# Start of the block: first RMS-norm statistics moved to the Scalar engine, and the first weight unit's operands handed over and multiplied in finer steps

A Trainium2 kernel in raw Bass, reviewed for correctness before it was run.

## The reference

~~~python
import jax, jax.numpy as jnp
from jax import lax
import numpy as np
D_MODEL = 2048
BATCH = 1
SEQ = 256
DEPTH = 1
CHUNK = 64
Q_BLOCK = 128
MIX_WIDTH = D_MODEL
EPS = 1e-6
MLA_HEADS = 8
MLA_Q_LORA = 512
MLA_KV_LORA = 256
MLA_NOPE = 128
MLA_ROPE = 64
MLA_V = 128
ROPE_BASE = 10000.0
SB_HEADS = 8
SB_DIM = 64
FOX_HEADS = 8
FOX_DIM = 64
IN_SIZES = (MLA_Q_LORA, MLA_KV_LORA, MLA_ROPE, 3 * SB_HEADS * SB_DIM, 3 * FOX_HEADS * FOX_DIM, FOX_HEADS)
IN_WIDTH = MLA_Q_LORA + MLA_KV_LORA + MLA_ROPE + 3 * SB_HEADS * SB_DIM + 3 * FOX_HEADS * FOX_DIM + FOX_HEADS
OUT_SIZES = (MLA_HEADS * MLA_V, SB_HEADS * SB_DIM, FOX_HEADS * FOX_DIM)
D_FF = 4 * D_MODEL
kernel_name = 'hybrid_mla_stickbreak_fox_block'
def rms_norm(x, g):
    xf = x.astype(jnp.float32)
    y = xf * lax.rsqrt(jnp.mean(xf * xf, axis=-1, keepdims=True) + EPS)
    return (y * g.astype(jnp.float32)).astype(x.dtype)
def split_sizes(p, sizes):
    idx, acc = [], 0
    for s in sizes[:-1]:
        acc += s
        idx.append(acc)
    return jnp.split(p, idx, axis=-1)
def rope_tables(seq_len, dim):
    pos = jnp.arange(seq_len, dtype=jnp.float32)
    inv = ROPE_BASE ** (-jnp.arange(0, dim, 2, dtype=jnp.float32) / dim)
    ang = pos[:, None] * inv[None, :]
    return jnp.cos(ang), jnp.sin(ang)
def apply_rope(x, cos, sin):
    x1, x2 = jnp.split(x.astype(jnp.float32), 2, axis=-1)
    return jnp.concatenate([x1 * cos - x2 * sin, x2 * cos + x1 * sin], axis=-1).astype(x.dtype)
def head_rms_norm(o, g):
    B, S, H, d = o.shape
    return rms_norm(o, g.reshape(H, d)).reshape(B, S, H * d)
def mla_attention(q_nope, q_rope, k_nope, k_rope, v):
    S = q_nope.shape[1]
    scale = (MLA_NOPE + MLA_ROPE) ** -0.5
    outs = []
    for i in range(S // Q_BLOCK):
        q0, q1 = i * Q_BLOCK, (i + 1) * Q_BLOCK
        s = (jnp.einsum('bqhd,bkhd->bhqk', q_nope[:, q0:q1], k_nope[:, :q1])
             + jnp.einsum('bqhd,bkd->bhqk', q_rope[:, q0:q1], k_rope[:, :q1])).astype(jnp.float32) * scale
        t_pos = jnp.arange(q0, q1)[:, None]
        s_pos = jnp.arange(q1)[None, :]
        allowed = s_pos < (t_pos // CHUNK + 1) * CHUNK
        p = jax.nn.softmax(jnp.where(allowed, s, -jnp.inf), axis=-1)
        outs.append(jnp.einsum('bhqk,bkhd->bqhd', p.astype(v.dtype), v[:, :q1]))
    return jnp.concatenate(outs, axis=1)
def stick_breaking_attention(q, k, v):
    S, d = q.shape[1], q.shape[3]
    scale = d ** -0.5
    outs = []
    for i in range(S // Q_BLOCK):
        q0, q1 = i * Q_BLOCK, (i + 1) * Q_BLOCK
        z = jnp.einsum('bqhd,bkhd->bhqk', q[:, q0:q1], k[:, :q1]).astype(jnp.float32) * scale
        t_pos = jnp.arange(q0, q1)[:, None]
        s_pos = jnp.arange(q1)[None, :]
        strict = s_pos < t_pos
        log_keep = jnp.where(strict, jax.nn.log_sigmoid(-z), 0.0)
        log_stick = lax.cumsum(log_keep, axis=3, reverse=True) - log_keep
        a = jnp.where(strict, jnp.exp(jax.nn.log_sigmoid(z) + log_stick), 0.0)
        outs.append(jnp.einsum('bhqk,bkhd->bqhd', a.astype(v.dtype), v[:, :q1]))
    return jnp.concatenate(outs, axis=1)
def forgetting_attention(q, k, v, log_f):
    S, d = q.shape[1], q.shape[3]
    scale = d ** -0.5
    F = jnp.swapaxes(jnp.cumsum(log_f, axis=1), 1, 2)
    outs = []
    for i in range(S // Q_BLOCK):
        q0, q1 = i * Q_BLOCK, (i + 1) * Q_BLOCK
        s = jnp.einsum('bqhd,bkhd->bhqk', q[:, q0:q1], k[:, :q1]).astype(jnp.float32) * scale
        s = s + F[:, :, q0:q1, None] - F[:, :, None, :q1]
        t_pos = jnp.arange(q0, q1)[:, None]
        s_pos = jnp.arange(q1)[None, :]
        p = jax.nn.softmax(jnp.where(s_pos <= t_pos, s, -jnp.inf), axis=-1)
        outs.append(jnp.einsum('bhqk,bkhd->bqhd', p.astype(v.dtype), v[:, :q1]))
    return jnp.concatenate(outs, axis=1)
def setup_inputs(seed: int = 0) -> dict:
    key = jax.random.key(seed)
    ks = jax.random.split(key, 20)
    n = jax.random.normal
    f32 = jnp.float32
    L, D = DEPTH, D_MODEL
    return {
        'x': n(ks[0], (BATCH, SEQ, D), f32),
        'c': n(ks[1], (BATCH, D), f32),
        'w_ada': n(ks[2], (L, D, 6 * D), f32) * (0.5 * D ** -0.5),
        'b_ada': n(ks[3], (L, 6 * D), f32) * 0.01,
        'norm_mix': 1.0 + 0.02 * n(ks[4], (L, D), f32),
        'w_in': n(ks[5], (L, D, IN_WIDTH), f32) * D ** -0.5,
        'q_norm': 1.0 + 0.02 * n(ks[6], (L, MLA_Q_LORA), f32),
        'w_uq': n(ks[7], (L, MLA_Q_LORA, MLA_HEADS * (MLA_NOPE + MLA_ROPE)), f32) * MLA_Q_LORA ** -0.5,
        'kv_norm': 1.0 + 0.02 * n(ks[8], (L, MLA_KV_LORA), f32),
        'w_ukv': n(ks[9], (L, MLA_KV_LORA, MLA_HEADS * (MLA_NOPE + MLA_V)), f32) * MLA_KV_LORA ** -0.5,
        'b_forget': 0.1 * n(ks[10], (L, FOX_HEADS), f32),
        'out_norm': 1.0 + 0.02 * n(ks[11], (L, MIX_WIDTH), f32),
        'w_out': n(ks[12], (L, MIX_WIDTH, D), f32) * MIX_WIDTH ** -0.5,
        'norm_ffn': 1.0 + 0.02 * n(ks[13], (L, D), f32),
        'w_ff1': n(ks[14], (L, D, D_FF), f32) * D ** -0.5,
        'w_ff2': n(ks[15], (L, D_FF, D), f32) * D_FF ** -0.5,
        'final_norm': 1.0 + 0.02 * n(ks[16], (D,), f32),
    }
def reference(x, c, w_ada, b_ada, norm_mix, w_in, q_norm, w_uq, kv_norm, w_ukv, b_forget,
              out_norm, w_out, norm_ffn, w_ff1, w_ff2, final_norm):
    B, S, _ = x.shape
    cos, sin = rope_tables(S, MLA_ROPE)
    c_act = jax.nn.silu(c)
    for l in range(DEPTH):
        mod = c_act @ w_ada[l] + b_ada[l]
        sh_a, sc_a, g_a, sh_m, sc_m, g_m = [m[:, None, :] for m in jnp.split(mod, 6, axis=-1)]
        h = rms_norm(x, norm_mix[l]) * (1.0 + sc_a) + sh_a
        p = h @ w_in[l]
        p_cq, p_ckv, p_kr, p_sb, p_fox, p_f = split_sizes(p, IN_SIZES)
        q = (rms_norm(p_cq, q_norm[l]) @ w_uq[l]).reshape(B, S, MLA_HEADS, MLA_NOPE + MLA_ROPE)
        kv = (rms_norm(p_ckv, kv_norm[l]) @ w_ukv[l]).reshape(B, S, MLA_HEADS, MLA_NOPE + MLA_V)
        q_nope = q[..., :MLA_NOPE]
        q_rope = apply_rope(q[..., MLA_NOPE:], cos[None, :, None, :], sin[None, :, None, :])
        k_nope, v_mla = kv[..., :MLA_NOPE], kv[..., MLA_NOPE:]
        k_rope = apply_rope(p_kr, cos[None], sin[None])
        o_mla = mla_attention(q_nope, q_rope, k_nope, k_rope, v_mla)
        q_sb, k_sb, v_sb = [t.reshape(B, S, SB_HEADS, SB_DIM) for t in jnp.split(p_sb, 3, axis=-1)]
        o_sb = stick_breaking_attention(q_sb, k_sb, v_sb)
        q_fx, k_fx, v_fx = [t.reshape(B, S, FOX_HEADS, FOX_DIM) for t in jnp.split(p_fox, 3, axis=-1)]
        log_f = jax.nn.log_sigmoid((p_f + b_forget[l]).astype(jnp.float32))
        o_fx = forgetting_attention(q_fx, k_fx, v_fx, log_f)
        g_mla, g_sb, g_fx = split_sizes(out_norm[l], OUT_SIZES)
        o = jnp.concatenate([head_rms_norm(o_mla, g_mla), head_rms_norm(o_sb, g_sb),
                             head_rms_norm(o_fx, g_fx)], axis=-1)
        x = x + g_a * (o @ w_out[l])
        h = rms_norm(x, norm_ffn[l]) * (1.0 + sc_m) + sh_m
        x = x + g_m * (jnp.square(jax.nn.relu(h @ w_ff1[l])) @ w_ff2[l])
    return rms_norm(x, final_norm)
_drawn_inputs = setup_inputs
def setup_inputs(seed=0):
    import zlib
    import numpy as np
    out = dict(_drawn_inputs(seed))
    spreads = {}
    factors = {'b_ada': 2.997,
     'norm_mix': 8.0,
     'q_norm': 8.0,
     'kv_norm': 8.0,
     'b_forget': 8.0,
     'out_norm': 21.845,
     'norm_ffn': 16.76,
     'final_norm': 24.563}
    for name, (base, spread) in spreads.items():
        noise = np.random.default_rng([zlib.crc32(name.encode()), seed]).standard_normal(out[name].shape)
        drawn = base * np.exp(spread * noise) if base else spread * noise
        out[name] = __import__('jax').numpy.asarray(drawn.astype(out[name].dtype))
    for name, factor in factors.items():
        out[name] = (out[name] * factor).astype(out[name].dtype)
    return out
~~~

## The kernel before

This version passed the check below.

Parts that the change does not touch are left out, as marked.

~~~python
from contextlib import ExitStack
import numpy as np
import concourse.bass as bass
from concourse import mybir
P = 128
D, S, FF = 2048, 256, 8192
EPS = 1e-6
KT = D // P
H, QL, KVL, NOPE, ROPE, VD = 8, 512, 256, 128, 64, 128
DH = 64
CHUNK, ROPE_BASE = 64, 10000.0
MASKED = -1e30
BW = 512
UK = 2
UC = UK * BW
RING = 4
LOADS = 7
LAG = RING
U_IN = 8 * (KT // UK)
U_UQ, U_UKV = 3 * (QL // P // UK), 4 * (KVL // P // UK)
U_LAT = U_UQ + U_UKV
LAT_ENDS = [1, 3, 5, 6, 7, 8, 9]
U_OUT = (D // BW) * (KT // UK)
HALF = FF // 2 // P
U_FF1 = (FF // 2 // BW) * (KT // UK)
U_FF2 = (D // BW) * (HALF // UK)
B_LAT = U_IN
B_OUT = B_LAT + U_LAT
B_FF = B_OUT + U_OUT
UNITS = B_FF + 2 * (U_FF1 + U_FF2)
ADA = 4
SH_A, SC_A, G_A, SH_M, SC_M, G_M = range(6)
PARTS = (1, 1, 2, 2, 2)
PART_AT = (0, 1, 2, 4, 6, 8)
BLOCKS = 8
V_BLOCKS = (4, 7)
A_GA, A_SHM, A_SCM, A_GM, A_END = 32, 64, 96, 128, 160
WHOLE = 4
A_EARLY = 18
A_X, A_OUT = A_GA + A_EARLY, A_GA + A_EARLY + 48
# ... lines 41 to 56 left out
ADA_STOPS = ((4, 5, 6, 7, 8, 8, 9, 10, 11), (11, 12, 12, 13, 13, 14, 15, 16, 16),
             (16, 17, 18, 20, 21, 22, 24, 24, 24), (24, 25, 26, 28, 29, 30, 32, 34, 36),
             (36, 38, 40, 42, 44, 45, 46, 48, 50))
AHEAD_FIRST = (4, 4, 4, 5, 6, 6, 7, 8, 8)
PAIR_AT = (0, 9, 17, 19, 30, 34, 46, 50)
LOW_AT = (-1, 9, 17, 18, 30, 34, 46, 50)
def ada_ahead(u):
    if u < 9:
        return AHEAD_FIRST[u]
    if u < 17:
        return u
    return min(A_GA, 16 + (u - 16) // 2) if u < 52 else u - 20
USE_XS = 0
USE_IN = 1
USE_LST = 37
USE_OUT = 42
USE_FFN = 46
USE_FF1A, USE_FF2A, USE_FF1B, USE_FF2B, USE_END = 47, 55, 59, 67, 71
READY_XS, READY_ROT, READY_FFN, READY_END = 1, 2, 3, 4
R_MIX, R_CQ, R_CKV, R_O, R_FFN = 0, 8, 10, 11, 19
C_C, C_B, C_MIX, C_FFN, C_OUT, C_FIN, C_QN, C_KVN, C_BF, C_ONE, C_ID = np.cumsum(
    [0, D // P, 6 * KT, KT, KT, KT, KT, QL // P, KVL // P, 1, P]).tolist()
C_END = C_ID + P
K_ROT, K_COS, K_SIN, K_TRI, K_NEG, K_SEL, K_BF = np.cumsum([0, P, S, S, P, P, H]).tolist()
K_END = K_BF + 4 * P // 2
F32, F32R, BF16 = mybir.dt.float32, mybir.dt.float32r, mybir.dt.bfloat16
ALU, ACT, AX = mybir.AluOpType, mybir.ActivationFunctionType, mybir.AxisListType
SOFT, HEADS = 2 * H, 3 * H
AT_SB, AT_FX, AT_ML = 0, H, 2 * H
LAT_OF = ((0, 1), (2, 3), (4, 5), (6,), (7,), (8,), (9,))
TURN_LAG, WEIGH_LAG = 2, 3
STEPS = H + SOFT + WEIGH_LAG
OUT_BLOCK = (0, 0, 1, 1, 0, 0, 1, 1, 0, 0, 0, 0, 1, 1, 1, 1) + 8 * (2,) + 8 * (3,)
OUT_K = (0, 1, 0, 1, 2, 3, 2, 3, 4, 5, 6, 7, 4, 5, 6, 7) + 2 * tuple(range(8))
OUT_ENDS = (12, 16, 24, 32)
def ada_at(t):
    if t < H:
        return range(A_X + 7 * t // 2, A_X + 7 * (t + 1) // 2)
    at = lambda i: A_X + 28 + 20 * min(15, i) // 15
    return range(at(t - H), at(t - H + 1))
TAIL_SB, TAIL_PS = 4, 3
A_BACK = A_OUT + TAIL_SB
A_LOOP = A_BACK + TAIL_PS
# ... lines 100 to 104 left out
T_CQ, T_CKV, T_KR, T_F = 0, 4, 6, 7
def hybrid_block(nc, xt_in, cols_in, consts_in, w_whole, w_ada, weights, out):
    ctx = ExitStack()
    with ctx:
        def sb(name, shape, dt=F32, at=ctx):
            return at.enter_context(nc.sbuf_tensor(name, shape, dt))
        def sem(name):
            return ctx.enter_context(nc.semaphore(name))
# ... lines 113 to 176 left out
        probs = [scratch(tmp)[:, i * 384:i * 384 + 384] for i in range(2)]
        ps = [ctx.enter_context(nc.psum_tensor(f"ps{i}", [P, 4, 512], F32)) for i in range(2)]
        ld_cols, ld_const, ld_out = sem("ld_cols"), sem("ld_const"), sem("ld_out")
        ld_x = [sem(f"ld_x{i}") for i in range(4)]
        raw_full = [sem(f"raw_full{i}") for i in range(LOADS)]
        whole_full = [sem(f"whole_full{i}") for i in range(WHOLE)]
        ada_full = [sem(f"ada_full{i}") for i in range(ADA)]
        hi_done = sem("hi_done")
        lo_pool, lo_vec = sem("lo_pool"), sem("lo_vec")
        unit_used = sem("unit_used")
        psum_ready = sem("psum_ready")
        psum_free = sem("psum_free")
        ada_done = sem("ada_done")
        silu_step = sem("silu_step")
        c_spread, c_kept = sem("c_spread"), sem("c_kept")
        xn_first, xn_rest = sem("xn_first"), sem("xn_rest")
        t_done = sem("t_done")
        lat_summed = sem("lat_summed")
        one_added = sem("one_added")
        gain_ready = sem("gain_ready")
        zeroed = sem("zeroed")
        x_new = sem("x_new")
        x_gained = sem("x_gained")
        sq_done = sem("sq_done")
        ssq_done = sem("ssq_done")
        mean_done, root_done, rstd_ready = sem("mean_done"), sem("root_done"), sem("rstd_ready")
        t_ready = sem("t_ready")
        op_hi, op_lo = sem("op_hi"), sem("op_lo")
        relu_done, relu2, squared = sem("relu_done"), sem("relu2"), sem("squared")
        act_hi, act_lo = sem("act_hi"), sem("act_lo")
        part_done = sem("part_done")
# ... lines 208 to 230 left out
        block = ctx.enter_context(nc.Block())
        def split(use):
            if USE_OUT <= use < USE_FFN:
                return (ps[1][:, 2:4, :], ps[0][:, 2:4, :])[(use - USE_OUT) % 2]
            if use < USE_OUT:
                return ps[0][:, 2 * (use % 2):2 * (use % 2) + 2, :]
            return ps[use % 2][:, 0:2, :]
        def quarters(banks):
            return banks.rearrange("p b (h t) -> p (b h) t", h=2)
        def set_of(use):
            return quarters(split(use))
        latents = ps[0][:, 0:2, :]
        def in_use(p, b):
            return USE_IN + 8 * p + b + (1 if USE_IN + 8 * p + b >= USE_LST else 0)
        def mix_lo(eng, j):
            eng.wait_ge(op_hi, j + 1)
            eng.tensor_tensor(hT[:, 2 * j:2 * j + 2, 1, :], tmp[:, 2 * (j % 2):2 * (j % 2) + 2, :],
                              hT[:, 2 * j:2 * j + 2, 0, :].bitcast(F32), ALU.subtract).then_inc(op_lo, 1)
        def lo_ready(u):
            return (lo_pool, u + 1) if u < B_FF else (lo_vec, u - B_FF + 1)
        crep_all = ps[1][:, :, :].rearrange("p b n -> p (b n)")
        crep_ps = [crep_all[:, h * D // 2:(h + 1) * D // 2] for h in range(2)]
        def part_dest(b):
# ... lines 254 to 258 left out
            return qk[:, at:at + 4, :]
        def part_psum(b, use):
            return split(use) if b in V_BLOCKS else set_of(use)
        def ada_in_part(p, b):
# ... lines 263 to 289 left out
        def _(sp):
            def load_unit(u):
                slot = u % LOADS
                if u >= LOADS:
                    sp.wait_ge(*lo_ready(u - LOADS))
                sp.dma_start(raw[:, slot, :, :].rearrange("p k n -> p (k n)"),
                             weights[u, :, :]).then_inc(raw_full[slot], 16)
            def load_ada(a):
                if a >= WHOLE:
                    sp.wait_ge(ada_done, ada_before(a) + 1)
                sp.dma_start(ada_room(a), w_whole[a, :, :] if a < A_GA else w_ada[a - A_GA, :, :])\
                    .then_inc(ada_landed(a), 16)
            sp.dma_start(cols[:, :], cols_in).then_inc(ld_cols, 16)
            load_ada(0)
            for b in range(4):
# ... lines 305 to 340 left out
        def _(sc):
            def hi(u):
                sc.wait_ge(raw_full[u % LOADS], 16 * (u // LOADS + 1))
                if u >= RING:
                    sc.wait_ge(unit_used, u - RING + 1)
                sc.activation(w_hi[:, u % RING, :, :], raw[:, u % LOADS, :, :], ACT.Copy).then_inc(hi_done, 1)
            def square(blocks, it, blk, added):
                sc.wait_ge(x_new, 4 * blocks + 8 * it)
# ... lines 349 to 351 left out
            def final_gain(n, blk):
                sc.wait_ge(sq_done, 14 + n)
                for k in range(blk, blk + 4):
                    ins = sc.activation(xT[:, k, :], xT[:, k, :], ACT.Copy, scale=cols[:, C_FIN + k:C_FIN + k + 1])
                ins.then_inc(x_gained, 1)
            def square_tiles(blocks, added):
                sc.wait_ge(ssq_done, added)
                for n in range(4):
                    sc.wait_ge(x_new, 4 * blocks - 3 + n)
                    sc.activation(sq[:, n, :], xT[:, KT - 4 + n, :], ACT.Square).then_inc(sq_done, 1)
            def rough(n, halves=1):
                sc.wait_ge(mean_done, n)
                sc.activation(y0[:, 0:halves, :], rstd[:, 0:halves, :], ACT.Ln).then_inc(ln_step, 1)
                sc.wait_ge(ln_step, n)
                sc.activation(y0[:, 0:halves, :], y0[:, 0:halves, :], ACT.Exp, scale=-0.5).then_inc(root_done, 1)
            def mix_operand(j):
                sc.wait_ge(gain_ready, j + 1)
                sc.wait_ge(*((xn_first, j + 1) if j < 2 else (xn_rest, j // 2)))
                if j >= 2:
                    sc.wait_ge(op_lo, j - 1)
                else:
                    sc.wait_ge(psum_ready, READY_XS)
                for k in range(2):
                    ins = sc.activation(tmp[:, 2 * (j % 2) + k, :], xn[:, 2 * j + k, :], ACT.Identity,
                                        bias=mod[:, SH_A, 2 * j + k:2 * j + k + 1],
                                        scale=gain[:, 2 * j + k:2 * j + k + 1])
                ins.then_inc(t_done, 1)
                sc.wait_ge(t_done, j + 1)
                sc.activation(hT[:, 2 * j:2 * j + 2, 0, :], tmp[:, 2 * (j % 2):2 * (j % 2) + 2, :],
                              ACT.Copy).then_inc(op_hi, 1)
            def operand_hi(n, dst, bias):
                sc.wait_ge(t_ready, scaled(n) + 1)
                t = tmp[:, 2 * (n % 2):2 * (n % 2) + 2, :]
                if bias is None:
                    sc.activation(dst[:, :, 0, :], t, ACT.Copy).then_inc(op_hi, 1)
                else:
                    sc.activation(dst[:, 0, 0, :], t[:, 0, :], ACT.Identity, bias=bias[:, 0:1])
                    sc.activation(dst[:, 1, 0, :], t[:, 1, :], ACT.Identity, bias=bias[:, 1:2]).then_inc(op_hi, 1)
            sc.preload_act_table_set("natural_log_exp_and_others")
            sc.wait_ge(ld_cols, 16)
            sc.activation(c_act[:, :], cols[:, C_C:C_C + KT], ACT.Exp, scale=-1.0).then_inc(silu_step, 1)
            for b in range(4):
                sc.wait_ge(ld_x[b], 16)
                sc.activation(squares[b][:, :, :], xT[:, 4 * b:4 * b + 4, :], ACT.Square).then_inc(sq_done, 1)
            rough(1)
            hi(0)
            mix_operand(0)
            for u in range(1, RING):
                hi(u)
            u = RING
            for p, n in enumerate(PARTS):
                for b in range(BLOCKS):
                    for _ in range(n):
                        hi(u)
                        u += 1
                    if p == 0:
                        sc.wait_ge(unit_used, b + 1)
                        sc.activation(part_dest(b), part_psum(b, in_use(0, b)), ACT.Copy).then_inc(part_done, 1)
                        sc.wait_ge(part_done, b + 1)
                        sc.sem_inc(psum_free, 1)
                    if u in PAIR_AT:
                        mix_operand(PAIR_AT.index(u))
# ... lines 414 to 419 left out
                    elif b == 4:
                        sc.wait_ge(forget_step, 1)
                        sc.activation(fl, fx, ACT.Abs).then_inc(forget_step, 1)
                        sc.wait_ge(forget_step, 2)
                        sc.activation(fl, fl, ACT.Exp, scale=-1.0).then_inc(forget_step, 1)
                        sc.wait_ge(forget_step, 3)
                        sc.activation(fl, fl, ACT.Ln, bias=cols[0:H, C_ONE:C_ONE + 1]).then_inc(forget_step, 1)
                        sc.wait_ge(part_done, 8 * p + 3)
                        sc.activation(qk[:, 0:4, :], qk[:, 0:4, :], ACT.Copy, scale=DH ** -0.5).then_inc(q_scaled, 1)
                        rough(2, halves=2)
                    elif b == 5:
# ... lines 431 to 433 left out
                        sc.activation(o_tok[DH:P, 0, 0:4 * S], qk[DH:P, 4:8, :].rearrange("p a b -> p (a b)"),
                                      ACT.Copy).then_inc(k_copied, 1)
                    elif b == 6:
                        operand_hi(R_CQ + 2, lat[:, 4:6, :, :], None)
                    elif b == 7:
                        sc.wait_ge(part_done, 8 * p + 6)
                        sc.activation(qk[:, 8:12, :], qk[:, 8:12, :], ACT.Copy, scale=DH ** -0.5).then_inc(q_scaled, 1)
                        sc.wait_ge(part_done, 8 * p + 7)
                        sc.activation(o_tok[DH:P, 1, 0:4 * S], qk[DH:P, 12:16, :].rearrange("p a b -> p (a b)"),
                                      ACT.Copy).then_inc(k_copied, 1)
            dests = [q_nope[:, 0:4, :], q_nope[:, 4:8, :], rope_raw[:, :, :], k_nope[:, 0:4, :],
                     k_nope[:, 4:8, :], v_mla[:, :, 0:BW], v_mla[:, :, BW:2 * BW]]
            def read_latent(n):
                sc.wait_ge(unit_used, B_LAT + LAT_OF[n][-1] + 1)
                src = latents if n >= 5 else quarters(latents)
                sc.activation(dests[n], src, ACT.Copy, scale=(NOPE + ROPE) ** -0.5 if n < 3 else 1.0)\
                    .then_inc(latent_read, 1)
            def soft_parts(i):
# ... lines 452 to 456 left out
                sc.wait_ge(abs_done, i + 1)
                sc.activation(e, e, ACT.Exp, scale=-1.0).then_inc(exp_done, 1)
                sc.wait_ge(exp_done, i + 1)
                sc.activation(e, e, ACT.Ln, bias=cols[:, C_ONE:C_ONE + 1]).then_inc(ln_done, 1)
            def stick_probs(i):
                sc.wait_ge(sums_done, i + 1)
                if i >= 2:
                    sc.wait_ge(out_ready, i - 1)
                sc.activation(pt[:, i % 2, :], z_bank(i)[:, 0:3 * P], ACT.Exp).then_inc(stick_ready, 1)
            def soft_probs(j):
                p, at, s = probs[j % 2], soft_place(j), score_bank(j)
# ... lines 468 to 470 left out
                if j == 0:
                    sc.wait_ge(psum_ready, READY_ROT)
                    sc.wait_ge(rope_term, 1)
                sc.activation(p[:, 0:P], s[:, 0:P], ACT.Exp, bias=mx[:, j, 0:1], accum_out=row[:, 0, at:at + 1])
                sc.activation(p[:, P:3 * P], s[:, P:3 * P], ACT.Exp, bias=mx[:, j, 1:2],
                              accum_out=row[:, 1, at:at + 1]).then_inc(probs_ready, 1)
            def copy_pt(j):
                sc.wait_ge(probs_turned, j + 1)
                sc.wait_ge(out_ready, H - 1 + j)
                sc.activation(pt[:, j % 2, :], score_bank(j)[:, 0:3 * P], ACT.Copy).then_inc(probs_copied, 1)
            def square_outputs(n):
                sc.wait_ge(out_read, (2, 4, 6, 8)[n])
# ... lines 483 to 537 left out
            sc.wait_ge(c_kept, 1)
            sc.activation(crep_ps[0], c_rep[:, 0:D // 2], ACT.Copy).then_inc(c_back, 1)
            hi(B_OUT + LAG + 2)
            head_rough(2, AT_ML, H)
# ... lines 542 to 568 left out
            for half in range(2):
                base = B_FF + half * (U_FF1 + U_FF2)
                use1 = (USE_FF1A, USE_FF1B)[half]
                for it in range(4):
                    for b in range(2):
                        for j in range(8):
                            hi(base + LAG + 16 * it + 8 * b + j)
                        sc.wait_ge(unit_used, base + 8 * b + 8 + 16 * it)
                        sc.wait_ge(squared, 8 * half + b + 2 * it)
                        sc.activation(tmp[:, :, :], set_of(use1 + b + 2 * it), ACT.Relu).then_inc(relu_done, 1)
                        sc.wait_ge(relu2, 8 * half + b + 1 + 2 * it)
                        sc.activation(act[:, 4 * b + 8 * it:4 * b + 8 * it + 4, 0, :], tmp2[:, :, :],
                                      ACT.Copy).then_inc(act_hi, 1)
                def down(it, last=False):
                    for b in range(2):
# ... lines 584 to 598 left out
        @block.gpsimd
        def _(gp):
            def add_squares(n):
                gp.wait_ge(sq_done, n)
                gp.tensor_tensor(ssq[:, :, :], ssq[:, :, :], sq[:, :, :], ALU.add).then_inc(ssq_done, 1)
            def lo(u):
                slot = u % RING
                gp.wait_ge(hi_done, u + 1)
                gp.tensor_tensor(w_lo[:, slot, :, :], raw[:, u % LOADS, :, :], w_hi[:, slot, :, :].bitcast(F32),
                                 ALU.subtract).then_inc(lo_pool, 1)
            gp.memset(pT[:, 0, :], 1.0).then_inc(warm_ready, 1)
            y, t, r = y0[:, 0, :], tmp2[:, 0, :], rstd[:, 0, :]
            gp.wait_ge(root_done, 1)
            gp.tensor_tensor(t, y, y, ALU.mult).then_inc(first_newton, 1)
            gp.wait_ge(first_newton, 1)
            gp.tensor_tensor(t, t, r, ALU.mult).then_inc(first_newton, 1)
            gp.wait_ge(first_newton, 2)
            gp.tensor_scalar(t, t, -0.5, 1.5, ALU.mult, ALU.add).then_inc(first_newton, 1)
            gp.wait_ge(first_newton, 3)
            gp.tensor_tensor(r, t, y, ALU.mult).then_inc(rstd_ready, 1)
            gp.wait_ge(rstd_ready, 1)
            for k in range(2):
                gp.tensor_tensor(xn[:, 2 * k:2 * k + 2, :], xT[:, 2 * k:2 * k + 2, :],
                                 rstd[:, 0, :].unsqueeze(1).to_broadcast([P, 2, S]), ALU.mult).then_inc(xn_first, 1)
            for u in range(U_IN + 4):
                if u in LOW_AT:
                    gp.wait_ge(op_lo, LOW_AT.index(u))
                    mix_lo(gp, LOW_AT.index(u))
                if u == U_IN - 1:
                    gp.wait_ge(lo_pool, u)
                    gp.wait_ge(k_copied, 1)
# ... lines 630 to 634 left out
            gp.wait_ge(lo_pool, U_IN + 4)
            gp.wait_ge(unit_used, U_IN)
            gp.memset(foxA[:, :], 0.0).then_inc(fox_filled, 1)
            gp.memset(foxG[:, :], 0.0).then_inc(fox_filled, 1)
# ... lines 639 to 649 left out
            for v in range(4, 10):
# ... lines 651 to 658 left out
                if v == 7:
                    gp.wait_ge(lo_pool, B_LAT + v + 1)
                    gp.wait_ge(rope_done, 1)
                    gp.wait_ge(op_lo, R_CKV + 1)
                    for n in range(2):
                        r = DH * n
# ... lines 665 to 700 left out
        def _(ve):
            def lo(u):
                slot = u % RING
                ve.wait_ge(hi_done, u + 1)
                ve.tensor_tensor(w_lo[:, slot, :, :], raw[:, u % LOADS, :, :], w_hi[:, slot, :, :].bitcast(F32),
                                 ALU.subtract).then_inc(lo_vec, 1)
# ... lines 707 to 742 left out
            def make_gain(g, c, k0, n, last):
                ve.wait_ge(ada_done, last + 1)
                ve.tensor_tensor(gain[:, k0:k0 + n], mod[:, g, k0:k0 + n], cols[:, c + k0:c + k0 + n],
                                 ALU.mult).then_inc(gain_ready, 1)
            def slot_of(n):
                return tmp[:, 2 * (n % 2):2 * (n % 2) + 2, :]
            def scaled_pair(n, src, g, half):
                if n >= 2:
                    ve.wait_ge(op_lo, n - 1)
                for k in range(2):
                    ins = ve.scalar_tensor_tensor(out=slot_of(n)[:, k, :], in0=src[:, k, :], scalar=g[:, k:k + 1],
                                                  in1=rstd[:, half, :], op0=ALU.mult, op1=ALU.mult)
                ins.then_inc(t_ready, 1)
            def operand_lo(n, dst, bias):
                ve.wait_ge(op_hi, n + 1)
                if bias is None:
                    ve.tensor_tensor(dst[:, :, 1, :], slot_of(n), dst[:, :, 0, :].bitcast(F32),
                                     ALU.subtract).then_inc(op_lo, 1)
                else:
                    for k in range(2):
                        ins = ve.scalar_tensor_tensor(out=dst[:, k, 1, :], in0=slot_of(n)[:, k, :],
                                                      scalar=bias[:, k:k + 1], in1=dst[:, k, 0, :].bitcast(F32),
                                                      op0=ALU.add, op1=ALU.subtract)
                    ins.then_inc(op_lo, 1)
            def norm_t(r0, j):
                scaled_pair(r0 + j, xT[:, 2 * j:2 * j + 2, :], gain[:, 2 * j:2 * j + 2], 0)
            def norm_lo(r0, shift, j):
                operand_lo(r0 + j, hT[:, 2 * j:2 * j + 2, :, :], mod[:, shift, 2 * j:2 * j + 2])
            def add_block(p, b):
                use, dst = in_use(p, b), part_dest(b)
                if p == 1 and b == 0:
                    ve.wait_ge(psum_free, USE_IN + 9)
                ve.wait_ge(part_done, 8 if p == 1 else 8 * (p - 1) + b + 1)
                ve.wait_ge(unit_used, 8 * PART_AT[p] + PARTS[p] * (b + 1))
                ve.tensor_tensor(dst, dst, part_psum(b, use), ALU.add).then_inc(part_done, 1)
                ve.wait_ge(part_done, 8 * p + b + 1)
                ve.sem_inc(psum_free, 1)
            def gate_block(use, used, step, blocks, blk, g, it):
                ve.wait_ge(unit_used, used + step * it)
                for n in range(4):
                    x = xT[:, blk + n, :]
# ... lines 784 to 797 left out
            ve.wait_ge(silu_step, 3)
            ve.tensor_tensor(c_act[:, :], cols[:, C_C:C_C + KT], den, ALU.mult).then_inc(silu_step, 1)
            ve.wait_ge(one_added, 2)
            def mix_gain(j):
                ve.wait_ge(ada_done, 4 * j + 4)
                for k in range(2 * j, 2 * j + 2):
                    ins = ve.tensor_scalar(gain[:, k:k + 1], mod[:, SC_A, k:k + 1],
                                           cols[:, C_MIX + k:C_MIX + k + 1], None, ALU.mult)
                ins.then_inc(gain_ready, 1)
            def latent_means():
                banks = split(USE_LST)
                ve.wait_ge(lat_summed, 2)
                ve.wait_ge(xn_first, 2)
                for k, n_feat in enumerate((QL, KVL)):
                    ins = ve.tensor_scalar(rstd[:, k, :], banks[:, 0, k * S:(k + 1) * S], 1.0 / n_feat, EPS,
                                           ALU.mult, ALU.add)
                ins.then_inc(mean_done, 1)
                ve.wait_ge(ld_const, 16)
                ve.tensor_tensor(sp[:, 0, 0:S], pT[:, T_KR, :], consts[:, K_COS:K_COS + S], ALU.mult).then_inc(kr_term, 1)
                ve.wait_ge(kr_turned, 1)
                ve.tensor_tensor(sp[:, 1, 0:S], banks[:, 1, 0:S], consts[:, K_SIN:K_SIN + S],
                                 ALU.mult).then_inc(kr_term, 1)
                ve.wait_ge(kr_term, 2)
                ve.sem_inc(psum_free, 1)
                ve.tensor_tensor(pT[:, T_KR, :], sp[:, 0, 0:S], sp[:, 1, 0:S], ALU.add).then_inc(rope_done, 1)
            def normed_tiles(b):
                ve.tensor_tensor(xn[:, 4 * b:4 * b + 4, :], xT[:, 4 * b:4 * b + 4, :],
                                 rstd[:, 0, :].unsqueeze(1).to_broadcast([P, 4, S]), ALU.mult).then_inc(xn_rest, 1)
            ve.wait_ge(c_spread, 2)
            ada_tile(0)
            ada_tile(1)
            ve.wait_ge(psum_ready, READY_XS)
            mean(USE_XS, 0, 0, D).then_inc(mean_done, 1)
            ve.wait_ge(mean_done, 1)
            ve.sem_inc(psum_free, 1)
            for a in range(2, 4):
                ada_tile(a)
            mix_gain(0)
            mix_lo(ve, 0)
            ve.wait_ge(rstd_ready, 1)
            for p, n in enumerate(PARTS):
                last = p + 1 == len(PARTS)
                for b in range(BLOCKS):
                    todo = list(ada_in_part(p, b))
                    if not last:
                        if p == 0 and b == 0:
                            normed_tiles(1)
                        if p == 2 and b < 2:
                            normed_tiles(b + 2)
                        if p == 3 and b == 6:
# ... lines 848 to 1008 left out
            make_gain(SC_M, C_FFN, 0, KT, A_GM - 1)
            ve.wait_ge(gain_ready, 9)
            ve.wait_ge(psum_ready, READY_FFN)
            mean(USE_FFN, 1, 0, D).then_inc(mean_done, 1)
            ve.wait_ge(mean_done, 3)
            ve.sem_inc(psum_free, 1)
            invert(3)
# ... lines 1016 to 1022 left out
            for half in range(2):
# ... lines 1024 to 1057 left out
                else:
                    down(0)
                    down(1, last=True)
            ve.wait_ge(psum_ready, READY_END)
            mean(USE_END, 0, 0, D).then_inc(mean_done, 1)
            invert(4)
            for n in range(4):
# ... lines 1065 to 1077 left out
        def _(pe):
            def take(use):
                if use >= 1:
                    pe.wait_ge(psum_free, use)
            def unit(u, banks, rhs, kt0, ready, first, last):
                slot, low = u % RING, w_lo[:, u % RING, :, :]
                acc = quarters(banks)
                pe.wait_ge(*ready)
                pe.wait_ge(hi_done, u + 1)
                for k in range(UK):
                    for n in range(4):
                        w = w_hi[:, slot, k, n * P:(n + 1) * P]
                        for half in range(2):
                            pe.matmul(acc[:, n, :], w, rhs[:, kt0 + k, half, :],
                                      start=first and k == 0 and n % 2 == 0 and half == 0, stop=False,
                                      skip_group_check=True)
                pe.wait_ge(*lo_ready(u))
                for k in range(UK):
                    for n in range(4):
                        ins = pe.matmul(acc[:, n, :], low[:, k, n * P:(n + 1) * P], rhs[:, kt0 + k, 0, :],
                                        start=False, stop=last and k == UK - 1, skip_group_check=True)
                ins.then_inc(unit_used, 1)
            def turned_unit(u, acc, lhs, kt0, ready, first, last):
                slot, low = u % RING, w_lo[:, u % RING, :, :]
                pe.wait_ge(*ready)
                pe.wait_ge(hi_done, u + 1)
                for k in range(UK):
                    for t in range(2):
                        for half in range(2):
                            pe.matmul(acc[:, t, :], lhs[:, kt0 + k, half, t * P:(t + 1) * P], w_hi[:, slot, k, :],
                                      start=first and k == 0 and half == 0, stop=False, skip_group_check=True)
                pe.wait_ge(*lo_ready(u))
                for k in range(UK):
                    for t in range(2):
                        ins = pe.matmul(acc[:, t, :], lhs[:, kt0 + k, 0, t * P:(t + 1) * P], low[:, k, :],
                                        start=False, stop=last and k == UK - 1, skip_group_check=True)
                ins.then_inc(unit_used, 1)
            def product(u0, units, use, rhs, kt0, ready, turned=False, sums=False):
                take(use)
                for j in range(units):
                    if sums and j == units - 1:
                        first_sums(USE_END, 0, 6)
                    (turned_unit if turned else unit)(u0 + j, split(use), rhs, kt0 + UK * j, ready(j), j == 0,
                                                      j == units - 1)
            def first_sums(use, bank, added):
                s = ps[use % 2][:, bank, 0:S]
                take(use)
                pe.wait_ge(ssq_done, added)
                for k in range(4):
                    pe.matmul(s, ones, ssq[:, k, :], start=(k == 0), stop=False, skip_group_check=True)
            def last_sums(use, bank, squares):
                s = ps[use % 2][:, bank, 0:S]
                for k in range(4):
                    pe.wait_ge(sq_done, squares + k + 1)
                    ins = pe.matmul(s, ones, sq[:, k, :], start=False, stop=(k == 3), skip_group_check=True)
                ins.then_inc(psum_ready, 1)
            def keep_warm(n):
                for _ in range(n):
                    pe.matmul(ps[0][:, 3, 0:S], pT[:, 0, 0:P], pT[:, 0, :], start=True, stop=True)
            pe.wait_ge(warm_ready, 1)
            keep_warm(4)
            pe.wait_ge(ld_cols, 16)
            pe.wait_ge(silu_step, 4)
            for h in range(2):
                for k in range(8):
                    ins = pe.matmul(crep_ps[h][:, k * P:(k + 1) * P],
                                    c_act[:, 8 * h + k:8 * h + k + 1].to_broadcast([P, P]), ident,
                                    start=True, stop=True)
                ins.then_inc(c_spread, 1)
            for k in range(KT):
                if k % 4 == 0:
                    pe.wait_ge(sq_done, k // 4 + 1)
                ins = pe.matmul(ps[0][:, 0, 0:S], ones, squares[k // 4][:, k % 4, :], start=(k == 0), stop=(k == KT - 1))
            ins.then_inc(psum_ready, 1)
            pe.wait_ge(ada_done, 3)
            keep_warm(5)
            for p, n in enumerate(PARTS):
                for b in range(BLOCKS):
                    product(8 * PART_AT[p] + n * b, n, in_use(p, b), hT, 2 * PART_AT[p],
                            lambda j: (op_lo, PART_AT[p] + j + 1), turned=b in V_BLOCKS)
                    if p + 1 == len(PARTS) and b == 3:
                        take(USE_LST)
                        banks = split(USE_LST)
                        pe.wait_ge(sq_done, 5)
                        for k in range(4):
                            ins = pe.matmul(banks[:, 0, 0:S], ones, sq[:, k, :], start=(k == 0), stop=False,
                                            skip_group_check=True)
                        ins.then_inc(lat_summed, 1)
                        pe.wait_ge(sq_done, 6)
                        for k in range(2):
                            ins = pe.matmul(banks[:, 0, S:2 * S], ones, tmp2[:, k, :], start=False, stop=(k == 1),
# ... lines 1169 to 1173 left out
            def latent(n):
                if n:
                    pe.wait_ge(latent_read, n)
                else:
                    pe.wait_ge(psum_free, USE_OUT)
                units = LAT_OF[n]
                for j, v in enumerate(units):
# ... lines 1181 to 1183 left out
            def rotate_queries():
                pe.wait_ge(latent_read, 7)
                for b in range(2):
                    ins = pe.matmul(latents[:, b, :], consts[:, K_ROT:K_ROT + P],
                                    rope_raw[:, 2 * b:2 * b + 2, :], start=True, stop=True)
                ins.then_inc(psum_ready, 1)
            def stick_scores(i):
                z = z_bank(i)
# ... lines 1192 to 1194 left out
                if i == 0:
                    pe.wait_ge(k_zeroed, 2)
                    pe.wait_ge(q_scaled, 1)
                    pe.wait_ge(psum_free, USE_OUT + 1)
                if i == 2:
                    pe.wait_ge(ada_done, A_X)
# ... lines 1201 to 1203 left out
                pe.matmul(z[:, S:S + P], ident16, mask_sb, start=False, stop=True,
                          skip_group_check=True).then_inc(scores_done, 1)
            def stick_sums(i):
                z, e = z_bank(i), sp[:, i % 2, :]
# ... lines 1208 to 1211 left out
                pe.matmul(z[:, S:S + P], triangle, e[:, S:S + P], start=False, stop=True,
                          skip_group_check=True).then_inc(sums_done, 1)
            def weigh(o, p, v, d):
                pe.matmul(o[:, 0:d], p[:, 0:P], v[:, 0, :], start=True, stop=True)
# ... lines 1216 to 1358 left out
def kernel(x, c, w_ada, b_ada, norm_mix, w_in, q_norm, w_uq, kv_norm, w_ukv, b_forget,
# ... lines 1360 to 1378 left out
    parts = [units_of(w) for w in parts]
    parts[before_out] = parts[before_out][[8 * b + k for b, k in zip(OUT_BLOCK, OUT_K)]]
    weights = np.concatenate(parts)
    ada = a(w_ada)[0].T.reshape(6, KT, P, D)
    whole = np.stack([ada[g, kt] for g, kt, _ in map(ada_of, range(A_GA))])
    ada = np.stack([ada[g, kt, :, half * (D // 2):(half + 1) * (D // 2)]
                    for g, kt, half in map(ada_of, range(A_GA, A_END))])
    cols = np.zeros((P, C_END), f32)
    for at, v in ((C_B, a(b_ada)[0]), (C_MIX, a(norm_mix)[0]), (C_FFN, a(norm_ffn)[0]),
                  (C_OUT, a(out_norm)[0]), (C_FIN, final_norm), (C_QN, a(q_norm)[0]), (C_KVN, a(kv_norm)[0])):
        v = feature_columns(v)
        cols[:, at:at + v.shape[1]] = v
    cols[:, C_C:C_C + D // P] = feature_columns(a(c)[0])
    cols[:H, C_BF] = a(b_forget)[0]
    cols[:, C_ONE:C_ONE + P] = 1.0
    cols[:, C_ID:] = np.eye(P, dtype=f32)
    xt = a(x)[0].reshape(S, KT, P).transpose(2, 1, 0).reshape(P, -1)
    arrays = {"xt": xt, "cols": cols, "consts": shape_constants(), "whole": whole, "ada": ada, "weights": weights}
    arrays = {n: np.ascontiguousarray(v) for n, v in arrays.items()}
    nc = bacc.Bacc("TRN2", target_bir_lowering=False, num_devices=1, dynamic_dma_scratch_size=1024)
    aps = [nc.dram_tensor(f"in_{n}", v.shape, F32, kind="ExternalInput").ap() for n, v in arrays.items()]
    y = nc.dram_tensor("y", (P, KT * S), F32, kind="ExternalOutput").ap()
    hybrid_block(nc, *aps, y)
    r = run_bass_kernel_spmd(nc, [{f"in_{n}": v for n, v in arrays.items()}], core_ids=[0])
    got = r.results[0]["y"]
    return np.ascontiguousarray(got.reshape(P, KT, S).transpose(2, 1, 0).reshape(1, S, D))
~~~

## The change

The change shortens the path from the sum of squares of x to the first projection matmul. The Scalar engine reads the sums straight from PSUM, folds the mean and epsilon into the `Ln` through a new epsilon column, and writes the mean for the Newton step while GpSimd is already squaring the rough root. The first operand pair is produced one tile at a time, and a dedicated `first_unit` on the Tensor engine orders its matmuls as high-by-high, low-by-high and high-by-low, so each group waits only for what it reads. The Vector engine drops its mean step and goes straight through the first four modulation tiles.

~~~diff
--- before.py
+++ after.py
@@ -75,9 +75,10 @@
 READY_XS, READY_ROT, READY_FFN, READY_END = 1, 2, 3, 4
 R_MIX, R_CQ, R_CKV, R_O, R_FFN = 0, 8, 10, 11, 19
 C_C, C_B, C_MIX, C_FFN, C_OUT, C_FIN, C_QN, C_KVN, C_BF, C_ONE, C_ID = np.cumsum(
     [0, D // P, 6 * KT, KT, KT, KT, KT, QL // P, KVL // P, 1, P]).tolist()
-C_END = C_ID + P
+C_EPS = C_ID + P
+C_END = C_EPS + 1
 K_ROT, K_COS, K_SIN, K_TRI, K_NEG, K_SEL, K_BF = np.cumsum([0, P, S, S, P, P, H]).tolist()
 K_END = K_BF + 4 * P // 2
 F32, F32R, BF16 = mybir.dt.float32, mybir.dt.float32r, mybir.dt.bfloat16
 ALU, ACT, AX = mybir.AluOpType, mybir.ActivationFunctionType, mybir.AxisListType
@@ -188,8 +189,9 @@
         psum_free = sem("psum_free")
         ada_done = sem("ada_done")
         silu_step = sem("silu_step")
         c_spread, c_kept = sem("c_spread"), sem("c_kept")
+        tile_hi = sem("tile_hi")
         xn_first, xn_rest = sem("xn_first"), sem("xn_rest")
         t_done = sem("t_done")
         lat_summed = sem("lat_summed")
         one_added = sem("one_added")
@@ -363,8 +365,27 @@
                 sc.wait_ge(mean_done, n)
                 sc.activation(y0[:, 0:halves, :], rstd[:, 0:halves, :], ACT.Ln).then_inc(ln_step, 1)
                 sc.wait_ge(ln_step, n)
                 sc.activation(y0[:, 0:halves, :], y0[:, 0:halves, :], ACT.Exp, scale=-0.5).then_inc(root_done, 1)
+            def first_rough():
+                sums = ps[USE_XS % 2][:, 0, 0:S]
+                sc.wait_ge(psum_ready, READY_XS)
+                sc.activation(y0[:, 0, :], sums, ACT.Ln, scale=1.0 / D,
+                              bias=cols[:, C_EPS:C_EPS + 1]).then_inc(ln_step, 1)
+                sc.wait_ge(ln_step, 1)
+                sc.activation(y0[:, 0, :], y0[:, 0, :], ACT.Exp, scale=-0.5).then_inc(root_done, 1)
+                sc.activation(rstd[:, 0, :], sums, ACT.Identity, scale=1.0 / D,
+                              bias=cols[:, C_EPS:C_EPS + 1]).then_inc(mean_done, 1)
+                sc.wait_ge(mean_done, 1)
+                sc.sem_inc(psum_free, 1)
+            def first_operand():
+                sc.wait_ge(gain_ready, 1)
+                sc.wait_ge(xn_first, 1)
+                for k in range(2):
+                    sc.activation(tmp[:, k, :], xn[:, k, :], ACT.Identity, bias=mod[:, SH_A, k:k + 1],
+                                  scale=gain[:, k:k + 1]).then_inc(t_done, 1)
+                    sc.wait_ge(t_done, k + 1)
+                    sc.activation(hT[:, k, 0, :], tmp[:, k, :], ACT.Copy).then_inc(op_hi if k else tile_hi, 1)
             def mix_operand(j):
                 sc.wait_ge(gain_ready, j + 1)
                 sc.wait_ge(*((xn_first, j + 1) if j < 2 else (xn_rest, j // 2)))
                 if j >= 2:
@@ -375,9 +396,9 @@
                     ins = sc.activation(tmp[:, 2 * (j % 2) + k, :], xn[:, 2 * j + k, :], ACT.Identity,
                                         bias=mod[:, SH_A, 2 * j + k:2 * j + k + 1],
                                         scale=gain[:, 2 * j + k:2 * j + k + 1])
                 ins.then_inc(t_done, 1)
-                sc.wait_ge(t_done, j + 1)
+                sc.wait_ge(t_done, j + 2)
                 sc.activation(hT[:, 2 * j:2 * j + 2, 0, :], tmp[:, 2 * (j % 2):2 * (j % 2) + 2, :],
                               ACT.Copy).then_inc(op_hi, 1)
             def operand_hi(n, dst, bias):
                 sc.wait_ge(t_ready, scaled(n) + 1)
@@ -392,11 +413,11 @@
             sc.activation(c_act[:, :], cols[:, C_C:C_C + KT], ACT.Exp, scale=-1.0).then_inc(silu_step, 1)
             for b in range(4):
                 sc.wait_ge(ld_x[b], 16)
                 sc.activation(squares[b][:, :, :], xT[:, 4 * b:4 * b + 4, :], ACT.Square).then_inc(sq_done, 1)
-            rough(1)
+            first_rough()
             hi(0)
-            mix_operand(0)
+            first_operand()
             for u in range(1, RING):
                 hi(u)
             u = RING
             for p, n in enumerate(PARTS):
@@ -610,8 +631,9 @@
             y, t, r = y0[:, 0, :], tmp2[:, 0, :], rstd[:, 0, :]
             gp.wait_ge(root_done, 1)
             gp.tensor_tensor(t, y, y, ALU.mult).then_inc(first_newton, 1)
             gp.wait_ge(first_newton, 1)
+            gp.wait_ge(mean_done, 1)
             gp.tensor_tensor(t, t, r, ALU.mult).then_inc(first_newton, 1)
             gp.wait_ge(first_newton, 2)
             gp.tensor_scalar(t, t, -0.5, 1.5, ALU.mult, ALU.add).then_inc(first_newton, 1)
             gp.wait_ge(first_newton, 3)
@@ -825,12 +847,8 @@
                                  rstd[:, 0, :].unsqueeze(1).to_broadcast([P, 4, S]), ALU.mult).then_inc(xn_rest, 1)
             ve.wait_ge(c_spread, 2)
             ada_tile(0)
             ada_tile(1)
-            ve.wait_ge(psum_ready, READY_XS)
-            mean(USE_XS, 0, 0, D).then_inc(mean_done, 1)
-            ve.wait_ge(mean_done, 1)
-            ve.sem_inc(psum_free, 1)
             for a in range(2, 4):
                 ada_tile(a)
             mix_gain(0)
             mix_lo(ve, 0)
@@ -1096,8 +1114,26 @@
                     for n in range(4):
                         ins = pe.matmul(acc[:, n, :], low[:, k, n * P:(n + 1) * P], rhs[:, kt0 + k, 0, :],
                                         start=False, stop=last and k == UK - 1, skip_group_check=True)
                 ins.then_inc(unit_used, 1)
+            def first_unit(banks):
+                acc = quarters(banks)
+                pe.wait_ge(hi_done, 1)
+                for w, half in ((w_hi, 0), (w_lo, 0), (w_hi, 1)):
+                    for k in range(UK):
+                        if w is w_lo:
+                            pe.wait_ge(*lo_ready(0))
+                        elif half:
+                            pe.wait_ge(op_lo, 1)
+                        elif k == 0:
+                            pe.wait_ge(tile_hi, 1)
+                        else:
+                            pe.wait_ge(op_hi, 1)
+                        for n in range(4):
+                            ins = pe.matmul(acc[:, n, :], w[:, 0, k, n * P:(n + 1) * P], hT[:, k, half, :],
+                                            start=w is w_hi and half == 0 and k == 0 and n % 2 == 0,
+                                            stop=half == 1 and k == UK - 1, skip_group_check=True)
+                ins.then_inc(unit_used, 1)
             def turned_unit(u, acc, lhs, kt0, ready, first, last):
                 slot, low = u % RING, w_lo[:, u % RING, :, :]
                 pe.wait_ge(*ready)
                 pe.wait_ge(hi_done, u + 1)
@@ -1116,8 +1152,11 @@
                 take(use)
                 for j in range(units):
                     if sums and j == units - 1:
                         first_sums(USE_END, 0, 6)
+                    if u0 + j == 0:
+                        first_unit(split(use))
+                        continue
                     (turned_unit if turned else unit)(u0 + j, split(use), rhs, kt0 + UK * j, ready(j), j == 0,
                                                       j == units - 1)
             def first_sums(use, bank, added):
                 s = ps[use % 2][:, bank, 0:S]
@@ -1149,9 +1188,9 @@
                     pe.wait_ge(sq_done, k // 4 + 1)
                 ins = pe.matmul(ps[0][:, 0, 0:S], ones, squares[k // 4][:, k % 4, :], start=(k == 0), stop=(k == KT - 1))
             ins.then_inc(psum_ready, 1)
             pe.wait_ge(ada_done, 3)
-            keep_warm(5)
+            keep_warm(4)
             for p, n in enumerate(PARTS):
                 for b in range(BLOCKS):
                     product(8 * PART_AT[p] + n * b, n, in_use(p, b), hT, 2 * PART_AT[p],
                             lambda j: (op_lo, PART_AT[p] + j + 1), turned=b in V_BLOCKS)
@@ -1390,9 +1429,10 @@
         cols[:, at:at + v.shape[1]] = v
     cols[:, C_C:C_C + D // P] = feature_columns(a(c)[0])
     cols[:H, C_BF] = a(b_forget)[0]
     cols[:, C_ONE:C_ONE + P] = 1.0
-    cols[:, C_ID:] = np.eye(P, dtype=f32)
+    cols[:, C_ID:C_ID + P] = np.eye(P, dtype=f32)
+    cols[:, C_EPS] = EPS
     xt = a(x)[0].reshape(S, KT, P).transpose(2, 1, 0).reshape(P, -1)
     arrays = {"xt": xt, "cols": cols, "consts": shape_constants(), "whole": whole, "ada": ada, "weights": weights}
     arrays = {n: np.ascontiguousarray(v) for n, v in arrays.items()}
     nc = bacc.Bacc("TRN2", target_bir_lowering=False, num_devices=1, dynamic_dma_scratch_size=1024)
~~~

## The check

The check is the build for the chip, then a run in the instruction-level simulator with its race detector on. The run must end, and the outputs must be finite and agree with the reference within bounds. The ways it can end:

A. it passes
B. a data race: two accesses to the same memory (SBUF, PSUM or DRAM) that nothing orders, a PSUM bank conflict among them
C. a semaphore race: a wait that different increments can meet, or an increment or clear that is not ordered with a wait and can change what the wait sees
D. deadlock or hang: instructions wait on each other for ever, whether the build finds the cycle, the simulator stops, or the run times out
E. NaN or inf turns up in an output or on the way
F. wrong values: finite, but they differ from the reference by more than the check allows
G. a read of memory that was never written or still holds another tile's data, or an access out of bounds
H. the build refuses the kernel: no space, an operand or instruction that the hardware rules do not allow, or a check of the builder such as low-precision accumulation
I. the chip stops the program with an error

## The review, before the run

**PSUM sums of x (ps[0], bank 0).** PE writes them and raises `psum_ready`. `first_rough` opens with `sc.wait_ge(psum_ready, READY_XS)` and reads the bank twice, for `Ln` and for `Identity`. `psum_free` rises only after `sc.wait_ge(mean_done, 1)`, and `ln_step` was waited on before that, so both reads are finished. Bank 0 is next written by use 2, behind `take(2)`. Meanwhile `keep_warm` writes bank 3 and use 1 writes banks 2 and 3, so no bank is shared.

**psum_free.** One Vector increment became one Scalar increment, so the total is unchanged. The later waits (`USE_IN + 9`, `USE_OUT + 1`) imply one more increment than the visible uses give, so some hidden line supplies it. If it sits in the Vector preamble, it precedes `silu_step` 4. That leads to PE, `psum_ready` and the Scalar increment, so the order holds. The next eight increments are also on Scalar.

**rstd, y0 and mean_done.** GpSimd reads `y0` after `root_done`. It reads `rstd` only after the new `gp.wait_ge(mean_done, 1)`, placed before `t*r`. It overwrites `rstd` after `first_newton` 3. The second `mean_done` increment is in `latent_means`, after `ve.wait_ge(xn_first, 2)`, which follows GpSimd's wait. The counts 1, 2, 3, 4 still match `rough(2)` and `ve.wait_ge(mean_done, 3)`. `ln_step` and `root_done` still rise once each here.

**t_done.** `first_operand` adds two, with waits at 1 and 2. `mix_operand(1)` brings the count to 3 and waits for `j + 2` = 3. At j = 7 the count is 9 and the wait is 9. `mix_operand(0)` is no longer called, because u starts at 4 and is tested only after advancing.

**op_hi and tile_hi.** Tile 0 raises `tile_hi`; tile 1 raises `op_hi` to 1, as before. `mix_lo(ve, 0)` waits only for `op_hi` 1 but reads both tiles. The first copy precedes the second on the same in-order engine. `operand_hi` already relies on this form, with its first activation carrying no increment. The dropped `psum_ready` wait in `first_operand` is covered by `first_rough` on the same engine.

**first_unit.** Every operand has its wait:
- `w_hi` slot 0 has `hi_done` 1.
- `hT[:, 0, 0]` has `tile_hi`, and `hT[:, 1, 0]` has `op_hi`.
- `w_lo` has `lo_pool` 1.
- The low halves of `hT` have `op_lo` 1.

The three products equal those of `unit`. `start` is set on k = 0, n = 0 and n = 2, once per 2 KiB bank; n = 1 and n = 3 overwrite on cleared bits. `stop` falls on all four n of the last group. `PARTS[0]` is 1, so the accumulation group is exactly this unit. `unit_used` rises once, on the final matmul, so `hi(4)` and the part copy see the same count.

**Deadlock.** PE needs `ada_done` 3, which needs only `c_spread` and the loads. Scalar needs `gain_ready` 1 from Vector and `xn_first` 1 from GpSimd. GpSimd needs `root_done` and `mean_done`, both raised earlier by Scalar. `lo(0)` needs `hi_done` 1, and Scalar issues `hi(0)` before `first_operand`. `op_lo` 1 needs `op_hi` 1. There is no cycle.

**Columns.** C_ID is 311, C_EPS 439 and C_END 440. The host writes the identity into 311 to 438 and epsilon into 439. The extra column costs four bytes per partition.

**Numerics.** `Ln(sums/D + EPS)`, `Exp(-0.5 ...)` and one Newton step are the same formula as before. `Identity` is already used between `Exp` activations.

**Least trust.** Two more places depend on hidden lines. `ident` must be a 128-wide slice that does not end at `C_END`. In addition, `ada_done` 3 no longer implies `psum_ready`, so a load or tile that relied on it to overwrite a `squares` buffer would now race. `ada_tile(0)` and `ada_tile(1)` already ran before that wait, and the first four rooms appear to be loaded with no wait at all, so neither is likely to share space with `squares`.

Chances: A 82%, B 6%, C 3%, D 2%, E 1%, F 2%, G 1%, H 3%, I 0%.

Forecast: A

## The result

The version passed the check. It also gave the right result on a Trainium2 chip.

## Which parts matter

Each of these was run through the same check:

- the change without its part at lines 614 to 832 (from `gp.tensor_tensor(t, t, r, ALU.mult).then_inc(first_newton, 1)`) of the kernel before: failed with a data race ("PsumBankConflict: PSUM bank conflict (core 0): Activation READ(ps0) and the earlier DVE READ(ps0) both use PSUM bank 0, partitions 0-31, and nothing orders them: the earlier instruction is DVE instruction #10 and engine Activation is only synchronized with DVE instructions through #5. Two engines may not access one 2048-byte PSUM bank within the same 32-partition quadrant at the same time, reads included and whether or not their bytes overlap (here partitions 0-127 on DVE and 0-127 on Activation): the bank is one single-ported RAM per partition and the h")
- the change without its part at lines 1100 to 1120 (from `def turned_unit(u, acc, lhs, kt0, ready, first, last):`) of the kernel before: passed the check

## Why

**One reader of PSUM bank 0.** PE sums the squares of x into `ps[0][:, 0, 0:S]` and raises `psum_ready`. In the new version Scalar reads those sums, in `first_rough`, after `sc.wait_ge(psum_ready, READY_XS)`. The old Vector `mean(USE_XS, 0, 0, D)` is gone.

The first leave-out run decides how much that matters. It dropped both the new GpSimd wait and the removal of Vector's mean. Vector and Scalar then both waited on the same `psum_ready` value and read the same bank, with nothing between them. The tool reported "Activation READ(ps0) and the earlier DVE READ(ps0) both use PSUM bank 0". Two reads are enough: the Trainium skill's page "PSUM — Partial Sum Buffer" lists read against read among the collisions. The read had to be moved, not duplicated with no order between the two.

**Release of the bank.** `sc.sem_inc(psum_free, 1)` follows `sc.wait_ge(mean_done, 1)`, and the `Ln` was already waited on through `ln_step`. Both reads are over before the bank is handed on. `keep_warm` writes bank 3 and use 1 writes banks 2 and 3.

**rstd.** Scalar now raises `root_done` before it writes `rstd`. GpSimd may square `y0` early, but `t * r` reads `rstd`, so `gp.wait_ge(mean_done, 1)` stands before it. The same wait orders GpSimd's later overwrite of `rstd` after Scalar's write. Without it, `root_done` would cover only the rough root. That single omission was not run, since the leave-out run that lacked the wait also kept Vector's read and stopped there.

**t_done.** `first_operand` raises it twice, so `mix_operand(1)` must see 3 and `mix_operand(7)` must see 9, which `sc.wait_ge(t_done, j + 2)` gives. With the old `j + 1`, the wait at j = 1 would be for 2, already met, and the Copy could read `tmp` before its producers finished. Not run.

**Operand halves.** The tile-0 Copy raises `tile_hi` and the tile-1 Copy raises `op_hi`. `mix_lo(ve, 0)` reads both tiles after `op_hi` reaches 1. Both Copies run on Scalar in program order, and the check raised no fault over that order.

**first_unit.** It forms the same three products as `unit`. `start` is true only for `w_hi`, `half == 0`, `k == 0` and even n, so once per bank. Had the start test lost `half == 0` or `w is w_hi`, a later group would have cleared the written-bits and replaced the sum. Not run. The second leave-out run used plain `unit` for unit 0 and passed, with `tile_hi` raised and never waited on. So `first_unit` is a finer schedule of the same result, and the rest of the change passes the check without it.

**Columns.** C_ID is 311, C_EPS is 439 and C_END is 440. The host line had to become `cols[:, C_ID:C_ID + P]`, because an open slice would now be 129 wide for a 128-wide identity.

**Not settled.** The line that supplies the extra `psum_free` increment, the definition of `ident`, and the memory behind `squares` and `ada_room` are left out. The pass shows no fault there but does not show the ordering. No timing is shown, so whether the start got faster is open.

## On a chip

The version also gave the right result on a Trainium2 chip, so the questions a simulator pass usually leaves open are answered here only for the inputs used. Going from `keep_warm(5)` to `keep_warm(4)` may affect the array clock, which the Trainium skill's page "TensorE: Matmul & The Clock Gate" ties to recent activity; that is a matter of speed, and no timing is shown.

## The review in hindsight

The forecast was right. The steps that carried it were the ordering of both Scalar reads before `psum_free`, the placement of the new `mean_done` wait ahead of `t*r`, and the count of `t_done` up to 9 at j = 7. The comparison of `first_unit` with `unit` also held up: the run with plain `unit` in its place passed.

There is one gap in what is written. On the sums bank the review closed with "so no bank is shared" after setting only PE's writes against Scalar's two reads. It never stated that Vector no longer reads `ps[0]` bank 0 at that point, and under `psum_free` it treated the removed mean step as a count: "One Vector increment became one Scalar increment". Its last paragraph does weigh the removed wait, but for `squares` and not for this bank. The leave-out run shows that this removal is what keeps the bank free of a conflict. The deleted lines `mean(USE_XS, 0, 0, D)` and `ve.wait_ge(psum_ready, READY_XS)` in the diff would have supported that sentence.

The two places named as least trusted rest on lines that are left out, and the pass gives no sign of trouble there.

## What to carry to other kernels

When a PSUM read moves from one engine to another, check that the old read is really gone or is ordered against the new one: two engines released by the same semaphore may not read the same bank and 32-partition quadrant together, as the report of the first leave-out run says. Review such a move as a set, covering the read, the release of the bank, and every consumer that used to be ordered through the old engine. When a rewritten inner step can be swapped for the old one and both pass, as with `first_unit`, the rest of the change does not need it to pass; the step itself still has to be read, its products, its waits, its increments and where its accumulation starts among the things to check.
